# A change to a kernel

A Trainium2 kernel in raw Bass. Each change is traced through the code before it is run; then its result is given, and at the end why.

## The inputs

From the reference program:

~~~python
D_MODEL = 1024
BATCH = 1
SEQ = 512
DEPTH = 1
DEC_BATCH = 1
DEC_SEQ = 32
PAST_LEN = 128
CHUNK = 64
N_HEADS = D_MODEL // 128
HEAD_DIM = 64
V_DIM = 2 * HEAD_DIM
QK_WIDTH = N_HEADS * 2 * HEAD_DIM
V_WIDTH = N_HEADS * V_DIM
ROT_DIM = HEAD_DIM // 4
ROPE_THETA = 500000.0
ATTN_SCALE = HEAD_DIM ** -0.5
Q_BLOCK = 128
POOL_WINDOWS = (2, 4, 8, 16)
N_POOL_GROUPS = 4
POOL_WIDTH = D_MODEL // 2
POOL_GROUP_DIM = POOL_WIDTH // N_POOL_GROUPS
POOL_BUF = max(POOL_WINDOWS) - 1
N_EXPERT_GROUPS = 4
EXPERTS_PER_GROUP = 4
N_EXPERTS = N_EXPERT_GROUPS * EXPERTS_PER_GROUP
EXPERT_TOP_K = 2
EXPERT_HIDDEN = D_MODEL // 2
IN_WIDTH = POOL_WIDTH + 2 * QK_WIDTH + V_WIDTH + 2 * D_MODEL
IN_SPLITS = (POOL_WIDTH, POOL_WIDTH + QK_WIDTH, POOL_WIDTH + 2 * QK_WIDTH, POOL_WIDTH + 2 * QK_WIDTH + V_WIDTH)
RMS_EPS = 1e-6
kernel_name = 'hybrid_pool_diffattn_hiermoe_stream_step'
~~~

The reference program's inputs, by name, type and shape:

~~~text
x_prompt: float32 [1, 512, 1024]
x_sample: float32 [1, 32, 1024]
cache_k: float32 [1, 1, 128, 8, 128]
cache_v: float32 [1, 1, 128, 8, 128]
state_pool: float32 [1, 1, 15, 512]
norm_mix_g: float32 [1, 1024]
w_in: float32 [1, 1024, 5632]
b_gate: float32 [1, 2048]
lambda_q1: float32 [1, 64]
lambda_k1: float32 [1, 64]
lambda_q2: float32 [1, 64]
lambda_k2: float32 [1, 64]
subln_g: float32 [1, 128]
pool_w: float32 [1, 4, 128, 128]
pool_scale: float32 [1, 512]
w_pool_branch: float32 [1, 512, 1024]
w_attn_branch: float32 [1, 1024, 1024]
w_out: float32 [1, 1024, 1024]
norm_ffn_g: float32 [1, 1024]
w_router_group: float32 [1, 1024, 4]
b_router_group: float32 [1, 4]
w_router_expert: float32 [1, 4, 1024, 4]
b_router_expert: float32 [1, 4, 4]
w_expert_gate: float32 [1, 16, 1024, 512]
w_expert_up: float32 [1, 16, 1024, 512]
w_expert_down: float32 [1, 16, 512, 1024]
final_norm_g: float32 [1024]
~~~

## The kernel

This version passes the check below. Parts that the changes do not touch are left out, as marked.

~~~python
import math
from contextlib import ExitStack
import concourse.bass as bass
import numpy as np
from concourse import mybir
F32 = mybir.dt.float32
F32R = mybir.dt.float32r
I32 = mybir.dt.int32
ALU = mybir.AluOpType
ACT = mybir.ActivationFunctionType
AX = mybir.AxisListType
P = 128
D = 1024
KD = D // P
SEQ, DEC, PAST = 512, 32, 128
TOK = SEQ + DEC
HALF = TOK // 2
NT = 5
LAST = P - DEC
HEADS, HD, CHUNK = 8, 64, 64
POOLW, NG, GD, BUF = 512, 4, 128, 15
WINDOWS = (2, 4, 8, 16)
EPS = 1e-6
SCALE = HD ** -0.5
LAM_INIT = 0.8 - 0.6 * math.exp(-0.3 * 0)
ROT, THETA = 16, 500000.0
EXPERTS, EG, EPG, HID = 16, 4, 4, 512
# ... lines 28 to 30 left out
TILES_PER_EXPERT = -(-TOK // P)
ROWS = TILES_PER_EXPERT * EXPERTS
TILE_COLS = TILES_PER_EXPERT + 1
TAIL = 2
# ... lines 35 to 37 left out
SLOT = 1024
RA, S, RM = 4, 4, 24
C_ID, C_COS, C_SIN, C_INV, C_TRI, C_ONE = 0, 128, 288, 448, 508, 636
C_IOTA, C_VAL, C_LIST, C_STEP, C_TILE, C_NONE, C_SLOT, C_W = (
    764, 780, 785, 795, 799, 805, 806, 934)
def constants():
# ... lines 44 to 49 left out
    for col, f in ((C_COS, np.cos), (C_SIN, np.sin)):
# ... lines 51 to 54 left out
    c[:, C_TRI:C_TRI + P] = np.triu(np.ones((P, P)), 1)
    c[:, C_ONE:C_ONE + P] = 1.0
    c[:, C_IOTA:C_IOTA + EXPERTS] = np.arange(EXPERTS) - 99
    valid = np.ones((P, NT))
    valid[:LAST, 4] = 0
    c[:, C_VAL:C_VAL + NT] = valid
    tok = np.arange(NT * P).reshape(NT, P).T.astype(np.float32)
    tok[:, 4] = np.arange(SEQ - LAST, TOK)
    for k in range(2):
        c[:, C_LIST + NT * k:C_LIST + NT * (k + 1)] = valid * (2 * tok + k + 1)
    c[:, C_STEP:C_STEP + TILES_PER_EXPERT - 1] = P * np.arange(1, TILES_PER_EXPERT)
    c[:, C_TILE:C_TILE + TILE_COLS] = np.arange(TILE_COLS) % TILES_PER_EXPERT
    c[:, C_NONE] = NO_ROW + 1 + np.arange(P)
    c[:, C_SLOT:C_SLOT + P] = np.arange(P)
    return c
def build(nc, a, o):
    base0 = nc.sbuf_base
    base0 = (base0 + 63) // 64 * 64
    K = 1024
    ends = [0]
    def at(name, off, shape, dt=F32):
        n = int(np.prod(shape[1:])) * 4
        ends[0] = max(ends[0], off + n)
        return nc.alloc_sbuf_tensor_at(name, shape, dt, offset=base0 + off)
# ... lines 79 to 86 left out
    with ExitStack() as ctx:
        sem = lambda n: ctx.enter_context(nc.semaphore(n))
        wh = at("wh", 0, [P, S, SLOT], F32R)
        wl = at("wl", 16 * K, [P, S, SLOT], F32R)
        x = at("x", 32 * K, [P, NT, D])
        small = region(52 * K)
        cst = small("cst", [P, C_W])
        bg = small("bg", [P, 16])
# ... lines 95 to 100 stand in the diff
        warmed = small("warmed", [P, 1])
        rsx = small("rsx", [P, NT])
# ... lines 103 to 111 left out
        idi = small("idi", [P, ROWS + 2], I32)
        ydi = small("ydi", [P, ROWS + 2], I32)
        wr = small("wr", [P, KD, EG + EXPERTS])
        rb = small("rb", [P, EG + EXPERTS])
        idn = small("idn", [P, 2], I32)
# ... lines 117 to 123 left out
        HR = 58 * K + 64
# ... lines 125 to 150 left out
        r2 = region(HR)
        mh = r2("mh", [P, KD, TOK], F32R)
# ... lines 153 to 158 stand in the diff
        xh = r3("xh", [P, KD, P], F32R)
        xl = r3("xl", [P, KD, P], F32R)
        slot_hot = at("slot_hot", r3.pos[0], [P, 2, NT, P], F32R)
        hid = r3("hid", [P, HID])
        hsl = r3("hsl", [P, HID])
        hh = r3("hh", [P, 4, P], F32R)
        hl = r3("hl", [P, 4, P], F32R)
        item_w = at("item_w", r3.pos[0], [P, 2, 2, NT, TILE_COLS * EXPERTS], F32R)
# ... lines 167 to 175 left out
        mA = at("mA", 153 * K, [P, KD, TOK])
# ... lines 177 to 180 left out
        rawM = at("rawM", 99 * K, [P, RM, SLOT])
        r5 = region(195 * K)
        h2T = r5("h2T", [P, KD, P])
        lg = r5("lg", [P, NT, EG + EXPERTS])
        ra = [r5(f"ra{i}", [P, NT, EXPERTS]) for i in range(4)]
        chosen = r5("chosen", [P, 2, NT, EXPERTS])
        cum = r5("cum", [P, NT + 1, EXPERTS])
# ... lines 188 to 190 left out
        lv = r5("lv", [P, ROWS])
        lw = r5("lw", [P, ROWS])
        rt = r5("rt", [P, 16, NT])
        assert r5.pos[0] <= 203 * K, r5.pos[0]
        woh = [at(f"woh{i}", o * K, [P, 2, SLOT], F32R) for i, o in enumerate((99, 119))]
        wol = [at(f"wol{i}", o * K, [P, 2, SLOT], F32R) for i, o in enumerate((107, 127))]
        hb = at("hb", 187 * K, [P, 2, D])
# ... lines 198 to 202 left out
        gb = at("gb", 203 * K, [P, D])
# ... lines 204 to 210 left out
        ps = ctx.enter_context(nc.psum_tensor("ps", [P, 8, 512], F32))
        h2d = nc.dram_tensor("h2_rows", [TOK, D], F32, kind="Internal").ap()
        acc_rows = nc.dram_tensor("sum_rows", [TOK, D], F32, kind="Internal").ap()
        id_in, cst_in, w_small, x_in = sem("id_in"), sem("cst_in"), sem("w_small"), [sem(f"x_in{t}") for t in range(NT)]
        raw_in = [sem(f"raw_in{i}") for i in range(RA)]
        raw_h = [sem(f"raw_head{i}") for i in range(RA)]
        hi_done, lo_done, mm_done = sem("hi_done"), sem("lo_done"), sem("mm_done")
        dch, ach = sem("dve_chain"), sem("act_chain")
        ms_done, rt_done, xn_done, xt_mm, xt_hi, xt_lo = (sem(n) for n in (
            "ms_done", "root_done", "xn_done", "xt_mm", "xt_hi", "xt_lo"))
# ... lines 221 to 229 left out
        sq_done, cl_done, an_done, at_mm, at_hi, at_lo = sem("sq_done"), sem("clamp_done"), sem("an_done"), sem("at_mm"), sem("at_hi"), sem("at_lo")
        ab_sum, ab_hi, ab_lo, o_mm, o_ev = (sem(n) for n in (
            "ab_sum", "ab_hi", "ab_lo", "o_mm", "o_ev"))
        gb_in, h2_done, h2_mm, h2_ev, lg_mm, gd_done, ge_done, sel_done, pos_mm, hot_done, ls_mm, id_done, xg_clear = (
# ... lines 234 to 239 left out
        m_hi, m_lo, m_mm, p_go, xg_mm, xg_hi, xg_lo = (sem(n) for n in (
            "m_hi", "m_lo", "m_mm", "pool_go", "xg_mm", "xg_hi", "xg_lo"))
        si_done, hid_done, hid_mm, hid_hi, hid_lo, y_ev = (sem(n) for n in (
            "silu_done", "hid_done", "hid_mm", "hid_hi", "hid_lo", "y_ev"))
        g_in = [sem(f"gather_in{i}") for i in range(2)]
# ... lines 245 to 251 stand in the diff
        acc_in, wgt_done, lw_mm, lw_done = sem("acc_in"), sem("wgt_done"), sem("lw_mm"), sem("lw_done")
        y15_sum, rs15, y15_done = sem("last_sum"), sem("last_scale"), sem("last_done")
        g_ch, s_ch = sem("gather_copy"), sem("scatter_copy")
        id_m = cst[:, C_ID:C_ID + P]
        col = lambda t: slice(P * t, P * t + P) if t < 4 else slice(TOK - P, TOK)
        w_in = a["w_in"][0]
        def columns(w, c0, rows0, rows=4):
# ... lines 259 to 275 left out
        AB0 = GB0 + 8
        O0 = AB0 + 8
        NCH = O0 + 8
        LAST_ROWS, MAP = (next(j for j, (s, i, _) in enumerate(jobs) if (s, i) == v) for v in (("last", 0), ("pl", 1)))
        act_jobs = [j for j, (s, _, _) in enumerate(jobs) if s != "pA"]
        dve_jobs = [j for j, (s, _, _) in enumerate(jobs) if s in ("pl", "pA")]
# ... lines 282 to 290 stand in the diff
            return WH if n < GB0 else SLOT
        def later_source(n):
            if n < AB0:
# ... lines 294 to 308 left out
        new_k, new_v = o["new_k_prompt"][0, 0], o["new_v_prompt"][0, 0]
# ... lines 310 to 319 stand in the diff
            xp, xs = a["x_prompt"][0], a["x_sample"][0]
            sp.dma_start(x[:, 0, :], xp[0:P]).then_inc(x_in[0], 16)
            def load(n, src):
                if n >= RA:
                    sp.wait_ge(lo_done, n - RA + 1)
# ... lines 325 to 334 left out
            sp.dma_start(psc[:], a["pool_scale"][0].rearrange("(c p) -> p c", p=P), allow_slow_non_contiguous=True).then_inc(w_small, 16)
            sp.dma_start(sbg[:], a["subln_g"][0].rearrange("(p c) -> p c", c=1)).then_inc(w_small, 16)
            for i, n in enumerate(("lambda_q1", "lambda_k1", "lambda_q2", "lambda_k2")):
                sp.dma_start(lamv[:, i, :], a[n][0].partition_broadcast(P)).then_inc(w_small, 16)
            sp.dma_start(wr[:, :, 0:EG], a["w_router_group"][0].rearrange("(k p) g -> p k g", p=P)).then_inc(w_small, 16)
# ... lines 340 to 345 stand in the diff
                load(n, ws[n])
                if n == H0 - 1:
                    sp.wait_ge(ws_act, count(act_jobs, LAST_ROWS))
                    for k, dst in enumerate((o["new_pool_prompt"], o["new_pool_sample"])):
                        sp.dma_start(dst[0, 0], pst[P - BUF:P, k, :]).then_inc(out_done, 16)
# ... lines 351 to 396 left out
            def moe_load(slot, e, c):
                d = rawM[:, slot, :]
                if c < 8:
                    half, q = divmod(c, 4)
                    d = d.rearrange("p (k m n) -> p k m n", k=2, m=2)
                    for m in range(2):
                        src = moe_src[m][e, 2 * P * q:2 * P * (q + 1), 256 * half:256 * (half + 1)]
                        sp.dma_start(d[:, :, m, :], src.rearrange("(k p) n -> p k n", p=P)).then_inc(m_raw[slot], 16)
                else:
                    sp.dma_start(d, moe_src[2][e, P * (c - 8):P * (c - 7), :]).then_inc(m_raw[slot], 16)
            for n in range(O0, NCH):
                load(n, later_source(n))
            sp.wait_ge(ab_lo, 4)
            early = [4] + list(range(9, RM - 2))
# ... lines 411 to 427 stand in the diff
            def next_load(slot, e, c, n):
                sp.wait_ge(m_lo, n - RM + 1)
                sp.sem_inc(sp_go, 1)
# ... lines 431 to 437 left out
            with sp.If(more > 0):
                with sp.Fori(0, (ROWS - EXPERTS) // 2) as eh:
                    first = sp.snap((2 * eh) % EXPERTS)
# ... lines 441 to 450 left out
            for j, t in enumerate(FINAL):
                dst, r = (o["y_prompt"][0, t * P:(t + 1) * P], slice(0, P)) if t < 4 else (o["y_sample"][0], slice(LAST, P))
# ... lines 453 to 456 left out
            sp.wait_ge(y_out[1], 16 * pairs + Y0[1] + 16)
        @block.gpsimd
        def _(pool):
# ... lines 460 to 469 stand in the diff
                pool.tensor_copy(ydn[:, par:par + 1], idi[:, bass.ds(c, 1)]).then_inc(s_ch, 1)
                pool.wait_ge(s_ch, i + 1)
                pool.sem_inc(p_go, 1)
                pool.wait_ge(y_ev, 2 * i + 3)
                pool.sem_inc(p_go, 1)
                pool.wait_ge(y_out[1 - par], 16 * ip + Y0[1 - par] + 16 * par)
                pool.sem_inc(p_go, 1)
# ... lines 477 to 496 stand in the diff
            def pair(ip, ahead=None):
# ... lines 498 to 524 left out
            pool.indirect_dma_start(o["y_sample"][0], bass.IndirectOffsetOnAxis(ap=ids[:], axis=0),
                                    yb[:, 0, :], None, bounds_check=DEC - 1, oob_is_err=False).then_inc(y_out[1], 16)
        @block.scalar
        def _(act):
            def hi(n, w=None):
                if H0 <= n < GB0:
# ... lines 531 to 539 stand in the diff
                w = words(n)
                nc.scalar.activation(split_slot(n)[0][:, 0:w], rawA[:, n % RA, 0:w], ACT.Copy).then_inc(hi_done, 1)
            split = [0]
            def split_to(n):
                while split[0] <= n:
                    hi(split[0])
                    split[0] += 1
            def root(rows, t, scratch, done, src=x):
                roots[0] += 1
                nc.scalar.activation(scratch, src[rows, t, :], ACT.Square, accum_out=rsx[rows, t:t + 1]).then_inc(ach, 1)
                act.wait_ge(ach, roots[0])
                nc.scalar.activation(rsx[rows, t:t + 1], rsx[rows, t:t + 1], ACT.Sqrt, scale=1.0 / D,
                                     bias=eps[rows]).then_inc(done, 1)
            roots, every, warms = [0], slice(0, P), [0]
            def warm(function):
                warms[0] += 1
                if warms[0] > 1:
                    act.wait_ge(warm_chain, warms[0] - 1)
                nc.scalar.activation(warmed[:], eps[:], function).then_inc(warm_chain, 1)
# ... lines 559 to 582 left out
            nc.scalar.activation(U[:, :, BUF + SEQ:US], ps[:, 6, :].rearrange("p (g n) -> p g n", g=4)[:, :, 0:BUF],
# ... lines 584 to 590 stand in the diff
                b = 4 * (j % 2)
# ... lines 592 to 738 left out
            for t in range(NT):
# ... lines 740 to 742 left out
                nc.scalar.activation(hTh[:, :, c0:c0 + n0].rearrange("p (b k) n -> p b k n", b=2), v,
                                     ACT.Copy, scale=sbg[:, 0:1]).then_inc(at_hi, 1)
            split_to(AB0 + 3)
            for c in range(KD):
                if c == 0:
# ... lines 748 to 778 stand in the diff
                                     ps[:, 2:4, :].rearrange("p b (k n) -> p b k n", k=4), ACT.Copy).then_inc(xg_hi, 1)
            def item(ip, par, row=None, final=False):
# ... lines 781 to 810 left out
                act.wait_ge(y_out[par], Y0[par] + 16 * ip)
                act.wait_ge(lw_done, 1)
# ... lines 813 to 820 stand in the diff
            rows_hi(0, 0)
# ... lines 822 to 853 left out
        def _(dve):
            V = nc.vector
            links = [0]
            def link(ins, base=0):
                links[0] += 1
                ins.then_inc(dch, 1)
                dve.wait_ge(dch, base + links[0])
# ... lines 861 to 867 left out
            def split_to(n):
                while split[0] <= n:
                    lo(split[0])
                    split[0] += 1
# ... lines 872 to 894 left out
            for t in range(NT):
# ... lines 896 to 899 left out
                if t == 4:
# ... lines 901 to 913 stand in the diff
            def pool_steps():
# ... lines 915 to 1087 left out
            for t in range(NT + 1):
                if t:
                    dve.wait_ge(at_hi, t)
# ... lines 1091 to 1101 stand in the diff
                V.tensor_tensor(mA[:, 2 * m:2 * m + 2, :], mA[:, 2 * m:2 * m + 2, :], gt[:], ALU.add).then_inc(ab_sum, 1)
# ... lines 1103 to 1127 stand in the diff
                link(V.tensor_reduce(m, src, AX.X, ALU.max))
                link(V.tensor_tensor(scratch, src, bc(m, n), ALU.is_equal))
# ... lines 1130 to 1132 left out
            gmax, m1, m2 = rt[:, 0, :], rt[:, 1, :], rt[:, 2, :]
# ... lines 1134 to 1141 left out
            V.tensor_tensor(ra[1][:], ra[1][:], bc(cst[:, C_VAL:C_VAL + NT], EXPERTS), ALU.mult).then_inc(sel_done, 1)
            dve.wait_ge(sel_done, 1)
            link(V.tensor_copy(cum[:, 1, :], ra[1][:, 0, :]))
            for t in range(1, NT):
                ins = V.tensor_tensor(cum[:, t + 1, :], cum[:, t, :], ra[1][:, t, :], ALU.add)
# ... lines 1147 to 1154 stand in the diff
            V.tensor_tensor(oht[:, :, :, TAIL:], chosen[:, :, :, :EXPERTS - TAIL], kt(values, EXPERTS - TAIL), ALU.mult)
            link(V.tensor_tensor(oht[:, :, :, :TAIL], chosen[:, :, :, EXPERTS - TAIL:], kt(values, TAIL), ALU.mult))
# ... lines 1157 to 1167 left out
            for k in range(2):
                ins = V.tensor_tensor(slot_hot[:, k], pk[:, k].unsqueeze(2).broadcast_to([P, NT, P]),
                                      cst[:, C_SLOT:C_SLOT + P].unsqueeze(1).broadcast_to([P, NT, P]), ALU.is_equal)
# ... lines 1171 to 1176 stand in the diff
            link(V.tensor_tensor(rt[:, 4, :], rt[:, 4, :], rt[:, 3, :], ALU.mult))
            link(V.reciprocal(rt[:, 4, :], rt[:, 4, :]))
            link(V.tensor_copy(wgt[:, :, 0], rt[:, 4, :]))
# ... lines 1180 to 1189 stand in the diff
                                                 in0=item_hot[:, k].bitcast(F32).rearrange("p t j e -> p t (j e)"),
                                                 in1=w[:, :, k].unsqueeze(2).broadcast_to([P, NT, TILE_COLS * EXPERTS]),
                                                 op0=ALU.is_gt, op1=ALU.mult)
            ins.then_inc(wgt_done, 1)
            link(V.tensor_scalar(ids[:], ydi[:, ROWS - 1:ROWS], -2.0 * SEQ, None, ALU.add))
            V.tensor_scalar(ids[:], ids[:], 1, None, ALU.logical_shift_right).then_inc(ids_done, 1)
            def item(ip, par, final=False):
                i = 2 * ip + par
                n0 = 24 * ip + 12 * par
                def ahead(c):
                    if final and c >= 12:
# ... lines 1201 to 1207 stand in the diff
                for half in range(2):
                    hs = slice(256 * half, 256 * half + 256)
                    kk = slice(2 * half, 2 * half + 2)
# ... lines 1211 to 1224 left out
            def rows(i):
                dve.wait_ge(xg_hi, i + 1)
# ... lines 1227 to 1239 stand in the diff
                    item(ip, par)
            with dve.If(more > 0):
# ... lines 1242 to 1274 left out
        def _(pe):
            T = nc.tensor
            def three(out, sh, sl, mh_, ml_, start, stop, **kw):
                T.matmul(out, sh, mh_, start=start, stop=False, **kw)
                T.matmul(out, sh, ml_, start=False, stop=False, **kw)
                return T.matmul(out, sl, mh_, start=False, stop=stop, **kw)
# ... lines 1281 to 1491 left out
            for t in range(NT):
# ... lines 1493 to 1506 left out
                ins.then_inc(at_mm, 1)
            pe.wait_ge(at_lo, NT)
            for m in range(4):
# ... lines 1510 to 1548 stand in the diff
                     skip_group_check=True)
            pe.wait_ge(cum_done, 1)
            T.matmul(ps[:, 7, 0:NT * EXPERTS], ones, cum[:, 0:NT, :].rearrange("p t e -> p (t e)"), start=False, stop=True,
# ... lines 1552 to 1557 stand in the diff
                    ins = T.matmul(ps[:, 4, 0:ROWS], slot_hot[:, k, t, :],
# ... lines 1559 to 1571 stand in the diff
                for k in range(KD):
                    ins = T.transpose(ps[:, 2 + k // 4, P * (k % 4):P * (k % 4 + 1)], xg[:, par, P * k:P * k + P], id_m)
                ins.then_inc(xg_mm, 1)
            def item(ip, par, final=False):
                i = 2 * ip + par
                n0 = 24 * ip + 12 * par
                def up(c):
                    pe.wait_ge(m_lo, n0 + c + 1)
# ... lines 1580 to 1586 stand in the diff
                    pe.wait_ge(hid_done, 2 * i + half + 2)
# ... lines 1588 to 1590 left out
                def down(k, banks=(0, 1)):
                    c = 8 + k
# ... lines 1593 to 1599 stand in the diff
                pe.wait_ge(xg_lo, i + 1)
# ... lines 1601 to 1617 left out
            pe.sem_inc(m_mm, 1)
# ... lines 1619 to 1624 stand in the diff
            with pe.If(more > 0):
                with pe.Fori(EXPERTS // 2 - 1, ROWS // 2 - 1) as ip:
# ... lines 1627 to 1656 left out
~~~

## The check

Each version is built for the chip and then run in the instruction-level simulator with its race detector on. The run must end, and the outputs must be finite and agree with the reference within bounds. A version can fail by a data race, a semaphore race, a deadlock, NaN or inf, wrong values, a read of memory that it has not written, or a refusal by the build. The simulator fills memory that was never written with NaN and refuses most reads of bytes that still belong to an earlier tile.

## Change 1, to the kernel above

~~~diff
--- before.py
+++ after.py
@@ -95,6 +95,7 @@
         psc = small("psc", [P, NG])
         sbg = small("sbg", [P, 1])
         lamv = at("lamv", 98 * K, [P, 4, HD])
+        gk = at("gk", 97 * K, [P, KD])
         lame = small("lame", [P, 2])
         nlam = small("nlam", [P, 1])
         eps = small("eps", [P, 1])
@@ -153,6 +154,10 @@
         ml = r2("ml", [P, KD, TOK], F32R)
         rsq = at("rsq", r2.pos[0], [P, D])
         gt = r2("gt", [P, 2, TOK])
+        decm = r2("decm", [P, 2 * DEC * (KD + 1)], F32R)
+        decm_lo = decm[:, 2 * DEC:].rearrange("p (k n) -> p k n", k=KD)[:, :, 0:DEC]
+        decm_hi = decm[:, 2 * DEC:].rearrange("p (k n) -> p k n", k=KD)[:, :, DEC:2 * DEC]
+        ssx = r2("ssx", [P, NT, 2])
         assert r2.pos[0] <= 99 * K
         r3 = region(HR)
         xg = r3("xg", [P, 2, D])
@@ -245,7 +250,8 @@
         y_out = [sem(f"y_out{i}") for i in range(2)]
         Y0 = (3 * 16, 2 * 16)
         EXTRA = (ROWS - EXPERTS) // 2
-        LAST_SQUARES = 2 * NT + 3 + 1
+        LAST_SQUARES = 3 * NT + 3 + 1
+        eps_added, rs_last = sem("eps_added"), sem("rs_last")
         fy_in = [sem(f"fy_in{i}") for i in range(NT)]
         f_out, f_rt, f_done = (sem(n) for n in ("f_out", "f_root", "f_done"))
         ids_done = sem("ids_done")
@@ -282,9 +288,12 @@
         count = lambda js, j: sum(1 for v in js if v <= j)
         WH = 768
         FINAL = (0, 4, 1, 2, 3)
+        ORDER = (0, 1, 2, 4, 3)
+        LAST_TILE = ORDER[-1]
         HALVES = (slice(0, HD), slice(HD, P))
         X_BANKS, FIRST_SPLITS = (4, 0, 2, 6, 4), (-1, 0, 1, 2, 3)
         GATE_BLOCKS = {1: (2,), 3: (3,), 5: (4,)}
+        IDLE = (3, 2, 20, 12, 24, 0)
         def words(n):
             if n < H0:
                 return 512 if n == jobs[MAP][2][0] else SLOT
@@ -310,10 +319,13 @@
         new_ks, new_vs = o["new_k_sample"][0, 0], o["new_v_sample"][0, 0]
         moe_src = (a["w_expert_gate"][0], a["w_expert_up"][0], a["w_expert_down"][0])
         def split_slot(n):
-            if n < O0 + S:
+            if n < O0:
                 return wh[:, n % S, :], wl[:, n % S, :]
-            i, j = divmod(n - O0 - S, 2)
-            return woh[i][:, j, :], wol[i][:, j, :]
+            m, q = divmod(n - O0, 4)
+            if q < 2:
+                sl = (O0 + 2 * m + q) % S
+                return wh[:, sl, :], wl[:, sl, :]
+            return woh[m][:, q - 2, :], wol[m][:, q - 2, :]
         block = ctx.enter_context(nc.Block())
         @block.sync
         def _(sp):
@@ -340,6 +352,7 @@
             for g in range(EG):
                 sp.dma_start(wr[:, :, EG + EPG * g:EG + EPG * (g + 1)],
                              a["w_router_expert"][0, g].rearrange("(k p) e -> p k e", p=P)).then_inc(w_small, 16)
+            sp.dma_start(gk[:], a["norm_ffn_g"][0].rearrange("(k p) -> p k", p=P), allow_slow_non_contiguous=True).then_inc(w_small, 16)
             sp.dma_start(rb[:, 0:EG], a["b_router_group"][0].partition_broadcast(P)).then_inc(w_small, 16)
             sp.dma_start(rb[:, EG:20], a["b_router_expert"][0].rearrange("g e -> (g e)").partition_broadcast(P)).then_inc(w_small, 16)
             for n in range(4, H0):
@@ -411,17 +424,24 @@
             for s in early:
                 moe_load(s, s // 12, s % 12)
             sp.wait_ge(o_mm, NT)
-            for s in range(9):
+            for s in range(4):
+                moe_load(s, s // 12, s % 12)
+            def start_sums(i):
+                t = ORDER[i]
+                sp.wait_ge(o_ev, NT + i + 1)
+                dst, r = (acc_rows[t * P:(t + 1) * P], slice(0, P)) if t < 4 else (acc_rows[SEQ:TOK], slice(LAST, P))
+                sp.dma_start(dst, x[r, t, :]).then_inc(acc_in, 16)
+            for i in range(NT - 1):
+                start_sums(i)
+            sp.wait_ge(o_mm, 2 * NT)
+            for s in range(4, 9):
                 if s not in early:
                     moe_load(s, s // 12, s % 12)
+            start_sums(NT - 1)
             sp.wait_ge(h2_done, NT)
             sp.dma_start(gb[:], a["final_norm_g"].partition_broadcast(P)).then_inc(gb_in, 16)
-            for t in range(4):
-                sp.dma_start(acc_rows[t * P:(t + 1) * P], x[:, t, :]).then_inc(acc_in, 16)
-            sp.dma_start(acc_rows[SEQ:TOK], x[LAST:P, 4, :]).then_inc(acc_in, 16)
             for par in range(2):
                 sp.wait_ge(y_out[par], Y0[par])
-            sp.wait_ge(h2_mm, NT)
             for s in (RM - 2, RM - 1):
                 moe_load(s, 1, s % 12)
             sp.wait_ge(g_in[0], 16)
@@ -460,10 +480,11 @@
             def gather(i, par, c=None):
                 c = i if c is None else c
                 pool.tensor_copy(idn[:, par:par + 1], idi[:, bass.ds(c, 1)]).then_inc(g_ch, 1)
-                pool.wait_ge(g_ch, i + 1)
+                pool.wait_ge(g_ch, i - 1)
                 pool.sem_inc(p_go, 1)
-                pool.indirect_dma_start(xg[:, par, :], None, h2d[:, :],
-                                        bass.IndirectOffsetOnAxis(ap=idn[:, par:par + 1], axis=0),
+                fetch(par, idn[:, par:par + 1])
+            def fetch(par, rows):
+                pool.indirect_dma_start(xg[:, par, :], None, h2d[:, :], bass.IndirectOffsetOnAxis(ap=rows, axis=0),
                                         bounds_check=TOK - 1, oob_is_err=False).then_inc(g_in[par], 16)
             def scatter(i, ip, par, c=None):
                 c = i if c is None else c
@@ -477,20 +498,27 @@
                 pool.indirect_dma_start(acc_rows[:, :], bass.IndirectOffsetOnAxis(ap=ydn[:, par:par + 1], axis=0),
                                         yb[:, par, :], None, bounds_check=TOK - 1, oob_is_err=False,
                                         compute_op=ALU.add).then_inc(y_out[par], 16)
-            for t in range(NT):
-                pool.wait_ge(h2_done, t + 1)
+            for i, t in enumerate(ORDER):
+                if i == NT - 1:
+                    pool.wait_ge(y_out[i % 2], 16 * (i // 2))
+                    pool.sem_inc(p_go, 1)
+                    pool.wait_ge(rs_last, 1)
+                    pool.tensor_scalar(hb[:, i % 2, :], x[:, t, :], rsx[:, t:t + 1], None, ALU.mult).then_inc(xg_clear, 1)
+                    pool.wait_ge(xg_clear, 1)
+                    pool.tensor_tensor(hb[:, i % 2, :], hb[:, i % 2, :], gb[:], ALU.mult).then_inc(h2_done, 1)
+                pool.wait_ge(h2_done, i + 1)
                 if t < 4:
-                    pool.dma_start(h2d[t * P:(t + 1) * P], hb[:, t % 2, :]).then_inc(y_out[t % 2], 16)
+                    pool.dma_start(h2d[t * P:(t + 1) * P], hb[:, i % 2, :]).then_inc(y_out[i % 2], 16)
                 else:
-                    pool.dma_start(h2d[SEQ:TOK], hb[LAST:P, t % 2, :]).then_inc(y_out[t % 2], 16)
-            pool.wait_ge(o_mm, NT)
+                    pool.dma_start(h2d[SEQ:TOK], hb[LAST:P, i % 2, :]).then_inc(y_out[i % 2], 16)
+            pool.wait_ge(o_mm, 2 * NT)
             pool.memset(xg[:], 0.0).then_inc(xg_clear, 1)
-            pool.wait_ge(xg_clear, 1)
+            pool.wait_ge(xg_clear, 2)
             for par in range(2):
                 pool.wait_ge(y_out[par], Y0[par])
             pool.wait_ge(id_done, 1)
-            gather(0, 0)
-            gather(1, 1)
+            for par in range(2):
+                fetch(par, idi[:, par:par + 1])
             pool.wait_ge(acc_in, 16 * NT)
             pool.wait_ge(id_done, 1)
             more = pool.value_load(over[0:1, 0:1], min_val=0, max_val=1)
@@ -531,9 +559,13 @@
                     act.wait_ge(raw_h[n % RA], 32 * ((n - H0) // 4 + 1))
                 else:
                     act.wait_ge(*arrival(n))
-                if n >= O0 + S:
-                    act.wait_ge(at_mm, NT)
-                    if n >= O0 + S + 2:
+                if n >= O0:
+                    m, q = divmod(n - O0, 4)
+                    if q < 2:
+                        act.wait_ge(mm_done, O0 - 3 + 2 * m + q)
+                    elif m == 0:
+                        act.wait_ge(at_mm, NT)
+                    else:
                         act.wait_ge(mm_done, O0)
                 elif n >= S:
                     act.wait_ge(mm_done, n - S + 1)
@@ -584,7 +616,7 @@
                                  ACT.Copy).then_inc(st_ev, 1)
             act.wait_ge(lam_s, 1)
             nc.scalar.activation(lame[:], lame[:], ACT.Exp).then_inc(lam_e, 1)
-            act.wait_ge(w_small, 14 * 16)
+            act.wait_ge(w_small, 15 * 16)
             for j, (stage, i, chunks) in enumerate(jobs):
                 if chunks:
                     split_to(min(chunks[-1] + 3, H0 + 2))
@@ -748,31 +780,43 @@
                     act.wait_ge(gb_ev, KD)
                 nc.scalar.activation(gate[:, c, :], gate[:, c, :], ACT.Sigmoid, bias=bg[:, KD + c:KD + c + 1]).then_inc(gate_done, 1)
             for m in range(4):
-                split_to(AB0 + 2 * m + 4)
+                split_to(AB0 + 2 * m + (4 if m < 3 else 5))
                 act.wait_ge(ab_sum, m + 1)
                 nc.scalar.activation(mh[:, 2 * m:2 * m + 2, :], mA[:, 2 * m:2 * m + 2, :], ACT.Copy).then_inc(ab_hi, 1)
+            nc.scalar.activation(decm_hi, mA[:, :, SEQ:TOK], ACT.Copy).then_inc(ab_hi, 1)
             split_to(NCH - 1)
-            for t in range(NT):
-                act.wait_ge(o_ev, t + 1)
-                root(every, t, rsq[:], rt_done)
-                act.wait_ge(h2_mm, t + 1)
-                if t:
-                    act.wait_ge(lg_mm, t)
-                else:
-                    act.wait_ge(lo_done, NCH)
-                nc.scalar.activation(h2T[:].rearrange("p (b k) n -> p b k n", b=2),
-                                     ps[:, 4:6, :].rearrange("p b (k n) -> p b k n", k=4), ACT.Copy).then_inc(h2_ev, 1)
-            act.wait_ge(gd_done, 1)
-            nc.scalar.activation(rt[:, 8:13, :], rt[:, 8:13, :], ACT.Exp).then_inc(ge_done, 1)
-            warm(ACT.Silu)
             def m_hi_split(n, par, c, rnd, first=False):
                 slot = 12 * par + c
                 act.wait_ge(m_raw[slot], (32 if c < 8 else 16) * (rnd + 1))
                 if first:
-                    act.wait_ge(o_mm, NT)
+                    act.wait_ge(o_mm, NT if c < 2 else 2 * NT)
                 else:
                     act.wait_ge(m_mm, n - S + 2)
-                nc.scalar.activation(wh[:, c % S, :], rawM[:, slot, :], ACT.Copy).then_inc(m_hi, 1)
+                nc.scalar.activation(wh[:, (c + 1) % S, :], rawM[:, slot, :], ACT.Copy).then_inc(m_hi, 1)
+            for s in range(2 * NT):
+                m, i = divmod(s, NT)
+                t, hs = ORDER[i], slice(512 * m, 512 * m + 512)
+                act.wait_ge(o_ev, s + 1)
+                roots[0] += 1
+                nc.scalar.activation(rsq[:, 512 * (s % 2):512 * (s % 2) + 512], x[:, t, hs], ACT.Square, scale=D ** -0.5,
+                                     accum_out=ssx[:, t, m:m + 1]).then_inc(ach, 1)
+                act.wait_ge(h2_mm, s + 1)
+                if s >= 2:
+                    act.wait_ge(lg_mm, s - 1)
+                elif s == 0:
+                    act.wait_ge(lo_done, NCH)
+                nc.scalar.activation(h2T[:, 4 * (s % 2):4 * (s % 2) + 4, :],
+                                     ps[:, 4 + s % 2, :].rearrange("p (k n) -> p k n", k=4), ACT.Copy).then_inc(h2_ev, 1)
+                if m:
+                    act.wait_ge(ach, roots[0])
+                    act.wait_ge(eps_added, 1)
+                    nc.scalar.activation(rsx[:, t:t + 1], ssx[:, t, 1:2], ACT.Sqrt, bias=ssx[:, t, 0:1]).then_inc(rt_done, 1)
+                if s in (NT + 1, NT + 2):
+                    m_hi_split(s - NT - 1, 0, s - NT - 1, 0, first=True)
+            m_hi_split(2, 0, 2, 0, first=True)
+            act.wait_ge(gd_done, 1)
+            nc.scalar.activation(rt[:, 8:13, :], rt[:, 8:13, :], ACT.Exp).then_inc(ge_done, 1)
+            warm(ACT.Silu)
             def rows_hi(i, par):
                 act.wait_ge(xg_mm, i + 1)
                 nc.scalar.activation(xh[:].rearrange("p (b k) n -> p b k n", b=2),
@@ -813,8 +857,6 @@
                 for b in range(2):
                     nc.scalar.activation(yb[:, par, 512 * b:512 * b + 512], ps[:, 5 + b, :], ACT.Copy,
                                          scale=lw[:, row]).then_inc(y_ev, 1)
-            for c in range(3):
-                m_hi_split(c, 0, c, 0, first=True)
             act.sem_inc(y_ev, 1)
             act.wait_ge(id_done, 1)
             more = act.value_load(over[0:1, 0:1], min_val=0, max_val=1)
@@ -901,13 +943,14 @@
                     V.tensor_tensor(dec_lo.rearrange("p (b k) n -> p b k n", b=2), v, oh, ALU.subtract)
                 V.tensor_tensor(ol, v, oh, ALU.subtract).then_inc(xt_lo, 1)
                 split_to(FIRST_SPLITS[t])
-            dve.wait_ge(w_small, 14 * 16)
+            dve.wait_ge(w_small, 15 * 16)
             for i in range(2):
                 ins = V.scalar_tensor_tensor(out=lamv[:, 2 * i, :], in0=lamv[:, 2 * i, :], scalar=1.0,
                                              in1=lamv[:, 2 * i + 1, :], op0=ALU.mult, op1=ALU.mult,
                                              accum_out=lame[:, i:i + 1])
             ins.then_inc(lam_s, 1)
             V.tensor_scalar(sbg[:], sbg[:], 1.0 - LAM_INIT, None, ALU.mult)
+            V.tensor_tensor(wr[:], wr[:], gk[:].unsqueeze(2).broadcast_to([P, KD, EG + EXPERTS]), ALU.mult)
             dve.wait_ge(lam_e, 1)
             V.scalar_tensor_tensor(out=nlam[:], in0=lame[:, 1:2], scalar=-LAM_INIT, in1=lame[:, 0:1],
                                    op0=ALU.add, op1=ALU.subtract).then_inc(lam_done, 1)
@@ -1091,11 +1134,12 @@
                     v, oh, ol = rows_lo(t - 1, 2 * ((t - 1) % 4))
                     V.scalar_tensor_tensor(out=ol, in0=v, scalar=sbg[:, 0:1], in1=oh, op0=ALU.mult,
                                            op1=ALU.subtract).then_inc(at_lo, 1)
+            V.memset(decm[:, 0:2 * DEC].bitcast(F32), 0.0)
             for m in range(4):
                 b = 4 * (m % 2)
                 acc = ps[:, b:b + 4, 0:HALF].rearrange("p (c h) n -> p c h n", c=2)
                 four = lambda r: r.rearrange("p c (h n) -> p c h n", h=2)
-                split_to(AB0 + 2 * m + 4)
+                split_to(AB0 + 2 * m + (4 if m < 3 else 5))
                 dve.wait_ge(mm_done, AB0 + 2 * m + 2)
                 dve.wait_ge(gate_done, 2 * m + 2)
                 link(V.tensor_tensor(four(gt[:]), acc, four(gate[:, 2 * m:2 * m + 2, :]), ALU.mult))
@@ -1103,25 +1147,54 @@
                 dve.wait_ge(ab_hi, m + 1)
                 V.tensor_tensor(ml[:, 2 * m:2 * m + 2, :], mA[:, 2 * m:2 * m + 2, :],
                                 mh[:, 2 * m:2 * m + 2, :].bitcast(F32), ALU.subtract).then_inc(ab_lo, 1)
+            dve.wait_ge(ab_hi, 5)
+            V.tensor_copy(decm_lo, ml[:, :, SEQ:TOK].bitcast(F32)).then_inc(ab_lo, 1)
             split_to(NCH - 1)
+            def add_half(s):
+                m, i = divmod(s, NT)
+                t, hs = ORDER[i], slice(512 * m, 512 * m + 512)
+                dve.wait_ge(o_mm, s + 1)
+                if t < 4:
+                    V.tensor_tensor(x[:, t, hs], ps[:, s % 4, :], x[:, t, hs], ALU.add).then_inc(o_ev, 1)
+                else:
+                    link(V.tensor_tensor(x[LAST:P, t, hs], ps[2 * DEC:LAST, s % 4, :], x[LAST:P, t, hs], ALU.add))
+                    V.tensor_tensor(x[LAST:P, t, hs], ps[LAST:P, s % 4, :], x[LAST:P, t, hs], ALU.add).then_inc(o_ev, 1)
+            def normal_rows(i):
+                t = ORDER[i]
+                dve.wait_ge(o_ev, NT + i + 1)
+                dve.wait_ge(rt_done, NT + 2 + i)
+                if i == NT - 1:
+                    V.reciprocal(rsx[:, t:t + 1], rsx[:, t:t + 1]).then_inc(rs_last, 1)
+                    return
+                link(V.reciprocal(rsx[:, t:t + 1], rsx[:, t:t + 1]))
+                if i >= 2:
+                    dve.wait_ge(y_out[i % 2], 16 * (i // 2))
+                V.scalar_tensor_tensor(out=hb[:, i % 2, :], in0=x[:, t, :], scalar=rsx[:, t:t + 1], in1=gb[:],
+                                       op0=ALU.mult, op1=ALU.mult).then_inc(h2_done, 1)
+            def m_lo_split(c):
+                dve.wait_ge(m_hi, c + 1)
+                sl = (c + 1) % S
+                V.tensor_tensor(wl[:, sl, :], rawM[:, c, :], wh[:, sl, :].bitcast(F32), ALU.subtract).then_inc(m_lo, 1)
+            for s in range(NT):
+                add_half(s)
+            V.memset(cum[:, 0, :], 0.0)
+            dve.wait_ge(ach, 2 * NT)
+            V.tensor_scalar(ssx[:, :, 0], ssx[:, :, 0], EPS, None, ALU.add).then_inc(eps_added, 1)
             dve.wait_ge(gb_in, 32)
-            for t in range(NT):
-                dve.wait_ge(o_mm, t + 1)
-                link(V.tensor_tensor(x[:, t, :].rearrange("p (b n) -> p b n", b=2), ps[:, 2 * (t % 2):2 * (t % 2) + 2, :],
-                                     x[:, t, :].rearrange("p (b n) -> p b n", b=2), ALU.add))
-                dve.sem_inc(o_ev, 1)
-                dve.wait_ge(rt_done, NT + 2 + t)
-                link(V.reciprocal(rsx[:, t:t + 1], rsx[:, t:t + 1]))
-                if t >= 2:
-                    dve.wait_ge(y_out[t % 2], 16 * (t // 2))
-                    dve.wait_ge(h2_mm, t - 1)
-                V.scalar_tensor_tensor(out=hb[:, t % 2, :], in0=x[:, t, :], scalar=rsx[:, t:t + 1], in1=gb[:],
-                                       op0=ALU.mult, op1=ALU.mult).then_inc(h2_done, 1)
-            V.memset(cum[:, 0, :], 0.0)
-            dve.wait_ge(lg_mm, NT)
+            for i in range(NT):
+                if i == NT - 1:
+                    normal_rows(i - 1)
+                add_half(NT + i)
+                if 1 <= i < NT - 1:
+                    normal_rows(i - 1)
+                if 2 <= i < 4:
+                    m_lo_split(i - 2)
+            normal_rows(NT - 1)
+            dve.wait_ge(lg_mm, 2 * NT)
+            dve.wait_ge(rs_last, 1)
             bc = lambda r, n: r.unsqueeze(2).broadcast_to([P, NT, n])
-            link(V.tensor_tensor(lg[:], ps[:, 6, 0:NT * 20].rearrange("p (t n) -> p t n", t=NT),
-                                 rb[:].unsqueeze(1).broadcast_to([P, NT, 20]), ALU.add))
+            link(V.tensor_tensor(lg[:], ps[:, 6, 0:NT * 20].rearrange("p (t n) -> p t n", t=NT), bc(rsx[:], 20), ALU.mult))
+            link(V.tensor_tensor(lg[:], lg[:], rb[:].unsqueeze(1).broadcast_to([P, NT, 20]), ALU.add))
             iota = cst[:, C_IOTA:C_IOTA + EXPERTS].unsqueeze(1).broadcast_to([P, NT, EXPERTS])
             gl, el = lg[:, :, 0:EG], lg[:, :, EG:20]
             def first_max(src, n, m, onehot, scratch):
@@ -1147,8 +1220,6 @@
                 if t < NT - 1:
                     link(ins)
             ins.then_inc(cum_done, 1)
-            V.tensor_tensor(rt[:, 8:12, :].rearrange("p g t -> p t g"), gl, bc(gmax, EG), ALU.subtract)
-            V.tensor_tensor(rt[:, 12, :], m2, m1, ALU.subtract).then_inc(gd_done, 1)
             kt = lambda r, n: r.unsqueeze(3).broadcast_to([P, 2, NT, n])
             row = lambda c, n: cst[:, c:c + n].unsqueeze(1).unsqueeze(1).broadcast_to([P, 2, NT, n])
             values = cst[:, C_LIST:C_LIST + 2 * NT].rearrange("p (k t) -> p k t", k=2)
@@ -1171,6 +1242,12 @@
                 ins.then_inc(hot_done, 1)
             link(V.tensor_reduce(rt[:, 7, 0:1], ps[:, 7, 80:96], AX.X, ALU.max))
             V.tensor_scalar(over[:], rt[:, 7, 0:1], float(P), None, ALU.is_gt)
+            V.tensor_tensor(rt[:, 8:12, :].rearrange("p g t -> p t g"), gl, bc(gmax, EG), ALU.subtract)
+            V.tensor_tensor(rt[:, 12, :], m2, m1, ALU.subtract).then_inc(gd_done, 1)
+            dve.wait_ge(ls_mm, 1)
+            link(V.tensor_scalar(lv[:], ps[:, 4, 0:ROWS], 0.5, cst[:, C_NONE:C_NONE + 1], ALU.is_lt, ALU.mult))
+            link(V.scalar_tensor_tensor(out=ydi[:, 0:ROWS], in0=ps[:, 4, 0:ROWS], scalar=-1.0, in1=lv[:], op0=ALU.add, op1=ALU.add))
+            V.tensor_scalar(idi[:, 0:ROWS], ydi[:, 0:ROWS], 1, None, ALU.logical_shift_right).then_inc(id_done, 1)
             dve.wait_ge(ge_done, 1)
             link(V.tensor_reduce(rt[:, 3, :], rt[:, 8:12, :].rearrange("p g t -> p t g"), AX.X, ALU.add))
             link(V.tensor_scalar(rt[:, 4, :], rt[:, 12, :], 1.0, None, ALU.add))
@@ -1180,10 +1257,6 @@
             link(V.tensor_tensor(wgt[:, :, 1], rt[:, 4, :], rt[:, 12, :], ALU.mult))
             link(V.tensor_copy(wgh[:], wgt[:]))
             link(V.tensor_tensor(wgl[:], wgt[:], wgh[:].bitcast(F32), ALU.subtract))
-            dve.wait_ge(ls_mm, 1)
-            link(V.tensor_scalar(lv[:], ps[:, 4, 0:ROWS], 0.5, cst[:, C_NONE:C_NONE + 1], ALU.is_lt, ALU.mult))
-            link(V.scalar_tensor_tensor(out=ydi[:, 0:ROWS], in0=ps[:, 4, 0:ROWS], scalar=-1.0, in1=lv[:], op0=ALU.add, op1=ALU.add))
-            V.tensor_scalar(idi[:, 0:ROWS], ydi[:, 0:ROWS], 1, None, ALU.logical_shift_right).then_inc(id_done, 1)
             for part, w in ((0, wgh[:].bitcast(F32)), (1, wgl[:])):
                 for k in range(2):
                     ins = V.scalar_tensor_tensor(out=item_w[:, part, k], scalar=0.5,
@@ -1201,7 +1274,8 @@
                         return
                     slot = (12 * par + c) % RM
                     dve.wait_ge(m_hi, n0 + c + 1)
-                    V.tensor_tensor(wl[:, c % S, :], rawM[:, slot, :], wh[:, c % S, :].bitcast(F32),
+                    sl = (c + 1) % S
+                    V.tensor_tensor(wl[:, sl, :], rawM[:, slot, :], wh[:, sl, :].bitcast(F32),
                                     ALU.subtract).then_inc(m_lo, 1)
                 for c in range(3, 7):
                     ahead(c)
@@ -1227,13 +1301,11 @@
                 V.tensor_tensor(xl[:].rearrange("p (b k) n -> p b k n", b=2),
                                 ps[:, 2:4, :].rearrange("p b (k n) -> p b k n", k=4),
                                 xh[:].bitcast(F32).rearrange("p (b k) n -> p b k n", b=2), ALU.subtract).then_inc(xg_lo, 1)
-            for c in range(3):
-                dve.wait_ge(m_hi, c + 1)
-                V.tensor_tensor(wl[:, c, :], rawM[:, c, :], wh[:, c, :].bitcast(F32), ALU.subtract).then_inc(m_lo, 1)
+            m_lo_split(2)
             dve.sem_inc(hid_done, 1)
+            rows(0)
             dve.wait_ge(lw_mm, 1)
             V.tensor_copy(lw[:], ps[:, 4, ROWS:2 * ROWS]).then_inc(lw_done, 1)
-            rows(0)
             more = dve.value_load(over[0:1, 0:1], min_val=0, max_val=1)
             with dve.Fori(0, EXPERTS // 2 - 1) as ip:
                 for par in range(2):
@@ -1510,39 +1582,60 @@
                 if m >= 2:
                     pe.wait_ge(ab_lo, m - 1)
                 stationary([AB0 + 2 * m, AB0 + 2 * m + 1], 4 * (m % 2), hTh, hTl, 0, KD - 1)
-            def turn_rows(t):
-                pe.wait_ge(h2_done, t + 1)
-                if t:
-                    pe.wait_ge(h2_ev, t)
-                for k in range(KD):
-                    ins = T.transpose(ps[:, 4 + k // 4, P * (k % 4):P * (k % 4 + 1)], hb[:, t % 2, P * k:P * k + P], id_m)
+            def turn_half(s):
+                m, i = divmod(s, NT)
+                t = ORDER[i]
+                pe.wait_ge(o_ev, s + 1)
+                if s >= 2:
+                    pe.wait_ge(h2_ev, s - 1)
+                for k in range(4):
+                    ins = T.transpose(ps[:, 4 + s % 2, P * k:P * k + P], x[:, t, 512 * m + P * k:512 * m + P * k + P], id_m)
                 ins.then_inc(h2_mm, 1)
-            def logits(t):
-                pe.wait_ge(h2_ev, t + 1)
-                for k in range(KD):
-                    ins = T.matmul(ps[:, 6, 20 * t:20 * t + 20], h2T[:, k, :], wr[:, k, :], start=(k == 0), stop=(k == KD - 1))
+            def logits_half(s):
+                m, i = divmod(s, NT)
+                t = ORDER[i]
+                pe.wait_ge(h2_ev, s + 1)
+                for k in range(4):
+                    ins = T.matmul(ps[:, 6, 20 * t:20 * t + 20], h2T[:, 4 * (s % 2) + k, :], wr[:, 4 * m + k, :],
+                                   start=m == k == 0, stop=m == 1 and k == 3, skip_group_check=True)
                 ins.then_inc(lg_mm, 1)
-            for t in range(NT):
-                if t >= 2:
-                    pe.wait_ge(o_ev, t - 1)
-                    turn_rows(t - 2)
-                for m in range(2):
-                    for q in range(4):
-                        n = O0 + 4 * m + q
-                        if t == 0:
-                            pe.wait_ge(lo_done, n + 1)
+            def idle_products(n, bank, one, many):
+                for _ in range(n):
+                    T.matmul(ps[:, bank, :], one, many, start=True, stop=True)
+            chunk = (wh[:, 0, 0:P], wl[:, 0, 0:512])
+            slots = (slot_hot[:, 1, 0, :], slot_hot[:, 0, 0:4, :].rearrange("p t n -> p (t n)"))
+            for s in range(2 * NT):
+                m, i = divmod(s, NT)
+                t, bank = ORDER[i], ps[:, s % 4, :]
+                if s >= 4:
+                    pe.wait_ge(o_ev, s - 3)
+                if s == NT - 2:
+                    pe.wait_ge(ab_lo, 5)
+                for q in range(4):
+                    n = O0 + 4 * m + q
+                    if i == 0:
+                        pe.wait_ge(lo_done, n + 1)
+                        if m == 0:
                             pe.wait_ge(ab_lo, max(3, q + 1))
-                        h, l = split_slot(n)
-                        for kk in range(2):
-                            wc = slice(512 * kk, 512 * kk + 512)
-                            ins = three(ps[:, 2 * (t % 2) + m, :], mh[:, 2 * q + kk, col(t)], ml[:, 2 * q + kk, col(t)],
-                                        h[:, wc], l[:, wc], q == kk == 0, q == 3 and kk == 1)
-                    if m == 0 and t >= 2:
-                        logits(t - 2)
+                    h, l = split_slot(n)
+                    for j in (2 * q, 2 * q + 1):
+                        wc = slice(512 * (j % 2), 512 * (j % 2) + 512)
+                        if t < 4:
+                            ins = three(bank, mh[:, j, col(t)], ml[:, j, col(t)], h[:, wc], l[:, wc], j == 0, j == KD - 1)
+                        else:
+                            both = decm[:, 2 * DEC * j:2 * DEC * j + P]
+                            T.matmul(bank, both, h[:, wc], start=j == 0, stop=False)
+                            ins = T.matmul(bank, both, l[:, wc], start=False, stop=j == KD - 1)
+                    if q == 1 and s:
+                        turn_half(s - 1)
                 ins.then_inc(o_mm, 1)
-            for t in (NT - 2, NT - 1):
-                turn_rows(t)
-                logits(t)
+                if s:
+                    logits_half(s - 1)
+            idle_products(IDLE[0], 2, *chunk)
+            turn_half(2 * NT - 1)
+            idle_products(IDLE[1], 2, *chunk)
+            logits_half(2 * NT - 1)
+            idle_products(IDLE[2], 2, *chunk)
             pe.wait_ge(sel_done, 1)
             ones, tri = cst[:, C_ONE:C_ONE + P], cst[:, C_TRI:C_TRI + P]
             T.matmul(ps[:, 7, 0:NT * EXPERTS], tri, ra[1][:].rearrange("p t e -> p (t e)"), start=True, stop=False,
@@ -1552,6 +1645,7 @@
                      skip_group_check=True)
             T.matmul(ps[:, 7, NT * EXPERTS:(NT + 1) * EXPERTS], ones, cum[:, NT, :], start=True, stop=True,
                      skip_group_check=True).then_inc(pos_mm, 1)
+            idle_products(IDLE[3], 2, *chunk)
             for k in range(2):
                 pe.wait_ge(hot_done, k + 1)
                 for t in range(NT):
@@ -1559,13 +1653,7 @@
                                    item_hot[:, k, t].rearrange("p j e -> p (j e)")[:, TAIL:TAIL + ROWS],
                                    start=(k == t == 0), stop=(k == 1 and t == NT - 1))
             ins.then_inc(ls_mm, 1)
-            pe.wait_ge(wgt_done, 1)
-            for part in range(2):
-                for k in range(2):
-                    for t in range(NT):
-                        ins = T.matmul(ps[:, 4, ROWS:2 * ROWS], slot_hot[:, k, t, :], item_w[:, part, k, t, TAIL:TAIL + ROWS],
-                                       start=(part == k == t == 0), stop=(part == k == 1 and t == NT - 1))
-            ins.then_inc(lw_mm, 1)
+            idle_products(IDLE[4], 2, *slots)
             def gathered(ip, par, i):
                 pe.wait_ge(g_in[par], 16 * (ip + 1))
                 pe.wait_ge(xg_lo, i)
@@ -1580,7 +1668,7 @@
                     for kk in range(2):
                         k = 2 * (c % 4) + kk
                         wc = slice(512 * kk, 512 * kk + 512)
-                        ins = three(ps[:, c // 4, :], xh[:, k, :], xl[:, k, :], wh[:, c % S, wc], wl[:, c % S, wc],
+                        ins = three(ps[:, c // 4, :], xh[:, k, :], xl[:, k, :], wh[:, (c + 1) % S, wc], wl[:, (c + 1) % S, wc],
                                     k == 0, k == KD - 1)
                     ins.then_inc(m_mm, 1)
                 def turn_hidden(half):
@@ -1593,7 +1681,7 @@
                     pe.wait_ge(m_lo, n0 + c + 1)
                     for b in banks:
                         wc = slice(512 * b, 512 * b + 512)
-                        ins = three(ps[:, 5 + b, :], hh[:, k, :], hl[:, k, :], wh[:, c % S, wc], wl[:, c % S, wc],
+                        ins = three(ps[:, 5 + b, :], hh[:, k, :], hl[:, k, :], wh[:, (c + 1) % S, wc], wl[:, (c + 1) % S, wc],
                                     k == 0, k == 3)
                     if not (final and k == 2):
                         ins.then_inc(m_mm, 1)
@@ -1619,6 +1707,14 @@
             pe.wait_ge(id_done, 1)
             more = pe.value_load(over[0:1, 0:1], min_val=0, max_val=1)
             gathered(0, 0, 0)
+            pe.wait_ge(wgt_done, 1)
+            for part in range(2):
+                for k in range(2):
+                    for t in range(NT):
+                        ins = T.matmul(ps[:, 4, ROWS:2 * ROWS], slot_hot[:, k, t, :], item_w[:, part, k, t, TAIL:TAIL + ROWS],
+                                       start=(part == k == t == 0), stop=(part == k == 1 and t == NT - 1))
+            ins.then_inc(lw_mm, 1)
+            idle_products(IDLE[5], 7, *slots)
             with pe.Fori(0, EXPERTS // 2 - 1) as ip:
                 for par in range(2):
                     item(ip, par)
~~~

### Trace

1. The hunks in order.
   - `gk` at 97K; `decm`, `decm_lo`, `decm_hi` and `ssx` in region r2.
   - LAST_SQUARES, `eps_added`, `rs_last`, ORDER and IDLE are added or changed, and `split_slot` is remapped.
   - sync: `gk` load, split expert loads, `start_sums`.
   - pool: `fetch`, the last normalised tile, `xg_clear` 2.
   - scalar: waits in `hi`, the `decm_hi` copy, a ten-half loop, early `m_hi_split`.
   - vector: `wr` scaled by `gk`, `decm` memset and `decm_lo`, `add_half`, `normal_rows`, reordered list and weight steps.
   - tensor: half transposes and half logits in banks 4, 5 and 6, output products in banks 0 to 3, idle products in bank 2 (the bank 7 call has count 0), weight matmuls moved after `gathered(0, 0, 0)`.

2. Does r2 still fit below 99K? HR = 58*1024+64 = 59456. `mh` and `ml` take 17408 bytes each, to 94272; `gt` takes 4352, to 98624; `decm` is 576*4 = 2304, to 100928; `ssx` is 40, to about 100992. The limit is 101376, so it fits. `rsq` (4096 bytes) lies inside `gt`. `lamv` and `gk` overlap `decm`, but their last readers are earlier vector instructions. What else lies at 97K early is in left-out lines.

3. Is the `decm` layout right? For j = 0, `decm[:, 0:128]` is 64 zeros, lo0, hi0. For j = 1, columns 64 to 191 are lo0, hi0, lo1, hi1. Output partitions 64 to 95 therefore hold lo times (h+l), and 96 to 127 hold hi times (h+l); partitions 0 to 63 are unused. `add_half` reads `ps[2*DEC:LAST]` and `ps[LAST:P]` into x rows 96 to 127. The arithmetic holds. Rows 0 to 95 of tile 4 keep old finite x and are masked by C_VAL and C_LIST.

4. Who reads mA, and who overwrites it? mA is at 153K, 17408 bytes, so 153K to 170K. `rawM` slot s is at 99K+4sK: slot 13 is 151K to 155K and slot 17 is 167K to 171K. `early = [4] + list(range(9, RM - 2))` includes slots 13 to 17. The sync engine issues these after `sp.wait_ge(ab_lo, 4)`, an unchanged line.

5. The new scalar line is `activation(decm_hi, mA[:, :, SEQ:TOK], ACT.Copy).then_inc(ab_hi, 1)`, placed after the four `mh` copies. It raises ab_hi from 4 to 5 and reads mA at 153K + 2176k + 2048 for k = 0..7, inside slots 13 to 17. The fourth ab_lo comes from the vector subtract of m = 3, which waited only for `ab_hi` 4. The fifth ab_lo, after `dve.wait_ge(ab_hi, 5)`, is the first that follows the read. Sync waits for 4.

6. Does another sync wait close it? The preceding `load(n, ...)` waits `lo_done >= n - RA + 1`, at most NCH-4 = O0+4. The vector engine reaches that at m = 3 with `split_to(AB0 + 11)`, which is O0+3, before the fourth ab_lo. `moe_load` has no wait of its own. So the DMA writes of slots 13 to 17 and the scalar read of mA have no order. The read is likely finished in time, since the subtract covers more elements, but no semaphore says so. This is a data race.

7. Do the woh slots stay safe? woh0/wol0 cover slots 0 to 3, loaded after o_mm NT, when the m = 0 halves end. woh1/wol1 cover slots 5 to 8, loaded after 2*NT. Slots 22 and 23 cover `hb` and wait for y_out Y0 = 48 and 32, all five row DMAs. These are ordered.

8. Pool counts. `gather` now starts at i = 2, so g_ch reaches 1 and the wait is i-1 = 1. The last tile waits y_out[0] 32 (i = 0 and i = 2), then rs_last, which follows the vector's `o_ev` 10 wait. h2_done is four from vector and one from pool; the wait for 5 needs all. xg_clear goes 1 then 2. These match. Any waiter on p_go is not shown.

9. Can the ten-half loop block? At s = 5 scalar needs o_ev 6 and h2_mm 6; tensor gives the latter inside s = 6, after o_ev 6. Vector at i = 1 does `add_half(6)` before `normal_rows(0)`. At i = 4, `normal_rows(3)` precedes `add_half(9)` and needs h2_mm 9, issued within s = 9 before its o_mm. At the tail, s = 9 is turned after the loop. No cycle appears. Whether ach 2*NT covers all five first halves depends on earlier root calls in left-out lines.

10. Bank reuse: half s uses bank s%4 after o_ev s-3. Idle bank 2 was last used by s = 6, read before o_ev 9, which `turn_half(8)` awaited. The bank 7 call has count `IDLE[5]` = 0 and emits no idle products. These close.

11. Does the split logits accumulation survive in bank 6? `start=m == k == 0` is true at k = 0 of each of the five m = 0 halves, in columns 20t to 20t+19. The Trainium skill's page on PSUM, Partial Sum Buffer, states that a first-in-group matmul clears the written bits of the whole 2 KiB bank on the quadrants it writes. Run by hand: s = 0 sets bits for t = 0; s = 1 clears them and sets t = 1; and so on. After s = 4 only t = 3 has bits. At s = 5, t = 0, k = 0 with start False finds clear bits and overwrites the m = 0 sum. So t = 0, 1, 2, 4 keep only the second half of their logits. `skip_group_check=True` leaves no complaint from the group check. Routing would be wrong for most tokens: finite, wrong values, on every schedule.

12. Moved weight matmuls: they wait wgt_done and write bank 4 columns ROWS onward, after id_done closed the vector's list reads. Vector does `rows(0)` before `lw_mm`, matching tensor's order. `hid` overwrites `slot_hot` only after later expert products. Closed.

13. Two faults stand. The unordered pair on mA (scalar `decm_hi` read against the early expert loads) occurs before the logits and needs only an ordering check to be reported. The bank 6 clearing would show only when outputs are compared. The forecast is a data race met first, with wrong values behind it if the detector missed that pair.

Verdict before the run: it fails with a data race (chance of passing: 4 in 100).

### Result

The version failed with a data race.

~~~text
RaceCondition: Single-core race (core 0)
READ(ml_104) without proper synchronization with prior op WRITE(ml_104) which is DVE instruction #650, but this READ is only synchronized with DVE instructions through #649.
Prior Instruction I-3603 : DVE TensorTensor wait:S[ab_hi]>=4 out=[dt.float32r@ml_104_set+3264:[[4352, 128], [1, 1088]]] in=[dt.float32@mA_125_set+3264:[[4352, 128], [1, 1088]], dt.float32@mh_103_set+3264:[[4352, 128], [1, 1088]]] op=AluOpType.subtract  update:S[ab_lo]++1
Current Instruction I-3605 : DVE TensorCopy wait:S[ab_hi]>=5 out=[dt.float32r@decm_107_set+64:[[576, 128], [64, 8], [1, 32]]] in=[dt.float32@ml_104_set+512:[[4352, 128], [544, 8], [1, 32]]]  update:S[ab_lo]++1
~~~

## Trying a fix

The message names `ml`, not the mA pair of step 6. Prior I-3603, DVE #650, is the m = 3 subtract: `ab_hi` >= 4, write at offset 3264, then `ab_lo`. Current I-3605 is `decm_lo`'s copy; it waits only for `ab_hi` >= 5 and starts at 512. Its k = 6 and 7 rows lie in that write. The fifth `ab_hi` comes from scalar's mA copy, which needs no fourth `ab_lo`, so vector is synchronized only through #649. The added copy set this off. It must wait for its own fourth `ab_lo`. The same missing completion leaves steps 4 to 6: the early loads must wait for the fifth. Step 11's bank 6 clearing is mended too: zero the 100 logit columns after their last reader and accumulate without start.

~~~diff
--- before.py
+++ after.py
@@ -420,5 +420,5 @@
             for n in range(O0, NCH):
                 load(n, later_source(n))
-            sp.wait_ge(ab_lo, 4)
+            sp.wait_ge(ab_lo, 5)
             early = [4] + list(range(9, RM - 2))
             for s in early:
@@ -1149,5 +1149,7 @@
                                 mh[:, 2 * m:2 * m + 2, :].bitcast(F32), ALU.subtract).then_inc(ab_lo, 1)
             dve.wait_ge(ab_hi, 5)
+            dve.wait_ge(ab_lo, 4)
             V.tensor_copy(decm_lo, ml[:, :, SEQ:TOK].bitcast(F32)).then_inc(ab_lo, 1)
+            V.memset(ps[:, 6, 0:NT * 20], 0.0)
             split_to(NCH - 1)
             def add_half(s):
@@ -1598,5 +1600,5 @@
                 for k in range(4):
                     ins = T.matmul(ps[:, 6, 20 * t:20 * t + 20], h2T[:, 4 * (s % 2) + k, :], wr[:, 4 * m + k, :],
-                                   start=m == k == 0, stop=m == 1 and k == 3, skip_group_check=True)
+                                   start=False, stop=m == 1 and k == 3, skip_group_check=True)
                 ins.then_inc(lg_mm, 1)
             def idle_products(n, bank, one, many):
~~~

The vector wait completes all `ml` writes before the copy; sync's fifth count follows scalar's read of mA, and nothing leading to it needs an early load. The memset follows vector's last AB read of bank 6 and precedes `o_ev` 1, hence `h2_ev` 1 and the first logits. Accumulating onto zero is right whether bits are set or clear. Risks are left-out users of the enlarged regions, the reordered tail's counts, and numerical error elsewhere. A pass is somewhat likelier than not. Chance of passing: 66 in 100.

The patched version passed the check.

The run confirms that the three hunks together pass; the patched version was not run on a chip. The patch cures the reported fault. The `mA` pair did not lack "the same missing completion": the `ml` copy lacked the vector subtract's fourth `ab_lo`, the early loads the completion of scalar's fifth copy. The vector wait is needed, but sync's fifth `ab_lo` also waits for the `decm_lo` copy, which reads no `mA`. An added `sp.wait_ge(ab_hi, 5)` beside the old wait would have served, so that overlap is given up. The memset adds a vector instruction. No run tested the sync or bank 6 hunk alone, so neither is proven.

## Why change 1 failed

The rule comes from the message and from the Trainium skill's page "VectorE: DVE Perf Modes", which says the drain does not make a same-engine read-after-write safe. A wait on another engine's increment helps only if that increment follows the write, and the scalar copy of `mA` does not wait for it.

Before the change the printed reader of `ml` was the tensor engine, whose waits `pe.wait_ge(ab_lo, max(3, q + 1))` reach the fourth increment before the last blocks are used.

The chip hazard is real by that page, which measured stale tails. Whether these shapes go stale is unsettled: the copy reads other blocks before blocks 6 and 7, how many depending on the perf mode (not run).

The trace in hindsight. The forecast was right, but by a wrong cause: steps 4 to 6 blamed `mA` and passed over the `ml` pair. Step 5, "inside slots 13 to 17", and step 6, "DMA writes of slots 13 to 17", take in one slot too many: the new read starts at 155K, where slot 13 ends, so it meets only slots 14 to 17. Step 13, "Two faults stand", is false: the reported `ml` pair is a third.

The message settles neither other fault. The patched version has neither: sync waits for the fifth `ab_lo`, and the logits add onto zeroed columns with no start. Its pass does not show that the check would have failed on either.

Step 8's "starts at i = 2", step 9's `ach` count and step 12's `hid` timing rested on left-out lines.

To carry over. When a vector instruction reads what an earlier vector instruction wrote, check for a wait or an explicit drain between them, the wait on the writer's own increment or on one that follows the write's completion; a wait on another engine's semaphore orders the pair only if that increment follows the write's completion.
